# A change to a kernel

A Trainium2 kernel in raw Bass. Each change is traced through the code before it is run; then its result is given, and at the end why.

## The inputs

From the reference program:

~~~python
D_MODEL = 1024
BATCH = 1
SEQ = 256
DEPTH = 2
N_RET_HEADS = 4
RET_HEAD_DIM = 128
RET_WIDTH = N_RET_HEADS * RET_HEAD_DIM
POOL_WINDOWS = (2, 4, 8, 16)
POOL_GROUP_DIM = 128
POOL_WIDTH = len(POOL_WINDOWS) * POOL_GROUP_DIM
MIX_WIDTH = RET_WIDTH + POOL_WIDTH
IN_WIDTH = 4 * RET_WIDTH + POOL_WIDTH
CHUNK = 128
ROPE_BASE = 10000.0
CONV_WIDTH = 31
D_FF = -(-8 * D_MODEL // (3 * 256)) * 256
EPS = 1e-6
N_EVEN = (DEPTH + 1) // 2
N_ODD = DEPTH // 2
N_MIXERS = 2
CONV_WIDTH_2 = 3
HEAD_DIM = 64
N_Q_HEADS = D_MODEL // HEAD_DIM
N_KV_HEADS = 4
GROUP = N_Q_HEADS // N_KV_HEADS
WINDOW = 128
BLOCK = 128
D_FF_2 = ((8 * D_MODEL // 3 + 255) // 256) * 256
QKV_WIDTH = (N_Q_HEADS + 2 * N_KV_HEADS) * HEAD_DIM
N_CONV_LAYERS = (DEPTH + 1) // 2
N_ATTN_LAYERS = DEPTH // 2
_drawn_inputs = setup_inputs
def setup_inputs(seed=0):
    out = dict(first_inputs(seed))
    for name, value in second_inputs(seed + 1).items():
        if name != "x":
            out[name + "_2"] = value
    return out
def setup_inputs(seed=0):
    import zlib
    import numpy as np
    out = dict(_drawn_inputs(seed))
    spreads = {}
    factors = {'conv_b_pw1': 7.315,
     'conv_b_dw': 3.604,
     'conv_ln_b': 7.818,
     'conv_b_pw2': 4.713,
     'attn_q_gain_2': 5.508,
     'attn_k_gain_2': 7.588,
     'attn_sinks_2': 74.83}
    for name, (base, spread) in spreads.items():
        noise = np.random.default_rng([zlib.crc32(name.encode()), seed]).standard_normal(out[name].shape)
        drawn = base * np.exp(spread * noise) if base else spread * noise
        out[name] = __import__('jax').numpy.asarray(drawn.astype(out[name].dtype))
    for name, factor in factors.items():
        out[name] = (out[name] * factor).astype(out[name].dtype)
    return out
~~~

## The kernel

This version passes the check below. Parts that the changes do not touch are left out, as marked.

~~~python
from contextlib import ExitStack
import numpy as np
import concourse.bass as bass
from concourse import mybir
F32 = mybir.dt.float32
F32R = mybir.dt.float32r
I32 = mybir.dt.int32
ALU = mybir.AluOpType
ACT = mybir.ActivationFunctionType
AX = mybir.AxisListType
P = 128
D = 1024
T = 256
KD = D // P
FF = 2816
KF = FF // P
EPS = 1e-6
PIECE = 1024
# ... lines 19 to 44 stand in the diff
P2 = float(np.float32(np.round((TWO_PI - P1) * 2.0**17) / 2.0**17))
P3 = float(np.float32(np.round((TWO_PI - P1 - P2) * 2.0**27) / 2.0**27))
P4 = float(np.float32(TWO_PI - P1 - P2 - P3))
MAGIC = 1.5 * 2.0**23
HALF_PI = float(np.float32(np.pi / 2))
PI_IN = 3.1415925
G_QK, G_V, G_U, G_G, G_MO = 0, 64, 96, 128, 160
G_F0, G_PW1, G_PW2, G_F1 = 224, 752, 880, 944
G_CI, G_CO, G_F2 = 1472, 1664, 1728
G_Q0, G_KV, G_Q1, G_WO, G_F3 = 2256, 2288, 2320, 2352, 2416
TILES = 2944
PIECES = TILES // 8
G_FFN = (G_F0, G_F1, G_F2, G_F3)
UP_TILES = 16 * KF
def _marks():
    at = set(range(7, TILES, 8))
# ... lines 61 to 67 left out
def upto(g):
    assert g in MARKS
    return int(MARKED[g])
def stretch(ap, axis, n):
    shape = list(ap.shape)
    shape.insert(axis, n)
    return ap.unsqueeze(axis).broadcast_to(shape)
def halves(ap):
    return ap.rearrange("p (a b) -> p a b", a=2)
# ... lines 77 to 84 left out
ADD_AT = tally((i, 14 if i == 4 else 7) for i in range(8))
# ... lines 86 to 94 left out
    return KD * i + k + 1
def f_done(s, n):
    return FH_AT[s] + n + 1
UP_BANKS = (0, 1, 6, 2)
PAIRS = (0, 6, 4)
DOWN_BANKS = (3, 7, 6)
OUT_BANKS = (2, 3, 4, 5)
# ... lines 102 to 108 stand in the diff
        order += [("w", p, 0), ("w", p, 1)]
        if p < 6:
            order += [("s", p + 2, 0), ("s", p + 2, 1)]
        order.append(("v", p, 0))
        if p in (1, 2):
            order.append(("t", p + 1, 0))
    free = (0, 1, 6, 7)
    at = {key: free[n % 4] for n, key in enumerate(order)}
    before = {key: order[n - 4] if n >= 4 else None for n, key in enumerate(order)}
    return at, before
ATT_BANK, ATT_BEFORE = att_banks()
class Own:
    def __init__(self, sem):
        self.sem, self.n = sem, 0
    def mark(self, instruction):
# ... lines 124 to 130 stand in the diff
            return ctx.enter_context(nc.sbuf_tensor(name, shape, dt))
        def sem(name):
            return ctx.enter_context(nc.semaphore(name))
        raw_t = sb("raw_t", [P, RAW, CHUNK])
        hi_t = sb("hi_t", [P, RING, PIECE], F32R)
        lo_t = sb("lo_t", [P, RING, PIECE], F32R)
        h = sb("h", [P, KD, T])
        x2 = sb("x2", [P, KD, 2, T], F32R)
        f2 = sb("f2", [P, KF, 2, T], F32R)
        xh, xl, fh, fl = x2[:, :, 0, :], x2[:, :, 1, :], f2[:, :, 0, :], f2[:, :, 1, :]
        cst = sb("cst", [P, NCONST])
        col = sb("col", [P, NCOL])
        row = sb("row", [P, NROW])
        pw = sb("pw", [P, 4, P])
        one = sb("one", [P, P])
        mh = sb("mh", [P, 32])
        rbc = sb("rbc", [P, T])
        rb2 = sb("rb2", [P, T])
        ssum = sb("ssum", [P, T])
        sq = sb("sq", [P, 2, T])
        dg4 = sb("dg", [P, 4, P])
        st = sb("st", [P, 6, 2])
        ssum2 = sb("ssum2", [P, T])
        gg = sb("gg", [P, KD])
        scr = sb("scr", [P, SCR])
        banks = ctx.enter_context(nc.psum_tensor("banks", [P, 8, 512], F32))
        ident = cst[:, C_ID:C_ID + P]
        s_first, s_raw = sem("first"), [sem(f"raw{i}") for i in range(RAW)]
        s_x0, s_x1, s_cst, s_col0, s_col = sem("x0"), sem("x1"), sem("cst"), sem("col0"), sem("col")
        s_row, s_pw, s_pos, s_out = sem("row"), sem("pw"), sem("pos"), sem("out")
        s_hi, s_lo, s_tiles = sem("hi"), sem("lo"), sem("tiles")
        s_h, s_xh, s_xl, s_sq, s_ssum = sem("h"), sem("xh"), sem("xl"), sem("sq"), sem("ssum")
        s_one, s_mh, s_gg = sem("one"), sem("mh"), sem("gg")
        s_col_sums, s_mean, s_pow = sem("col_sums"), sem("mean"), sem("pow")
        s_dg, s_spread, s_rbc = sem("dg"), sem("spread"), sem("rbc")
        s_fh, s_fl = sem("fh"), sem("fl")
        dv, pl = Own(sem("dve_own")), Own(sem("pool_own"))
        def colv(name, i):
            return col[:, COLS[name] + i:COLS[name] + i + 1]
        def scratch(off, n):
            return scr[:, off:off + n]
# ... lines 172 to 180 left out
        def sync_program(e):
            e.dma_start(h[:, 0:2, :], xT[:, 0:2, :]).then_inc(s_x0, 16)
            e.dma_start(raw_t[:, 0, 0:PIECE], w[0, :, 0:PIECE]).then_inc(s_first, 16)
            e.dma_start(h[:, 2:8, :], xT[:, 2:8, :]).then_inc(s_x1, 16)
            e.dma_start(raw_t[:, 0, PIECE:CHUNK], w[0, :, PIECE:CHUNK]).then_inc(s_raw[0], 16)
            e.dma_start(col[:, FIRST_COLS:NCOL], cols[:, FIRST_COLS:NCOL]).then_inc(s_col, 16)
            load_chunk(e, 1)
            e.dma_start(cst[:, :], consts).then_inc(s_cst, 16)
            load_chunk(e, 2)
            e.dma_start(pw[:, :, :], poolw).then_inc(s_pw, 16)
# ... lines 191 to 196 stand in the diff
            e.wait_ge(s_out, 16 * KD)
        def raw_of(p):
            return raw_t[:, p // 2 % RAW, (p % 2) * PIECE:(p % 2 + 1) * PIECE]
        def arrived(e, p):
            if p == 0:
                e.wait_ge(s_first, 16)
            else:
                e.wait_ge(s_raw[p // 2 % RAW], 16 * (p // 2 // RAW + 1))
        def split_hi(e, p):
            arrived(e, p)
            if p >= RING:
                e.wait_ge(s_tiles, upto(8 * (p - RING) + 7))
            e.activation(hi_t[:, p % RING, :], raw_of(p), ACT.Copy).then_inc(s_hi, 1)
        def split_lo(e, p):
            if p >= RING:
                e.wait_ge(s_tiles, upto(8 * (p - RING) + 7))
            e.wait_ge(s_hi, p + 1)
            e.tensor_tensor(lo_t[:, p % RING, :], raw_of(p), hi_t[:, p % RING, :].bitcast(F32),
                            ALU.subtract).then_inc(s_lo, 1)
        hi_next, lo_next = [RING - 1], [RING - 1]
        def hi_to(e, c):
            while hi_next[0] < PIECES and 8 * (hi_next[0] - 4) + 3 <= c:
                split_hi(e, hi_next[0])
                hi_next[0] += 1
        def lo_to(e, c):
            while lo_next[0] < PIECES and 8 * (lo_next[0] - 3) + 3 <= c:
                split_lo(e, lo_next[0])
                lo_next[0] += 1
        def act_xh(e, i, k):
            if i:
                e.wait_ge(s_h, h_done(i, k))
            e.activation(xh[:, k, :], h[:, k, :], ACT.Copy, scale=gain(i, k)).then_inc(s_xh, 1)
        def dve_xl(e, i, k):
            e.wait_ge(s_xh, x_done(i, k))
            e.scalar_tensor_tensor(xl[:, k, :], h[:, k, :], gain(i, k), xh[:, k, :].bitcast(F32), ALU.mult,
                                   ALU.subtract).then_inc(s_xl, 1)
        def act_square(e, i, k):
            two = i == 4
            for n, (dst, by) in enumerate(((ssum, {}), (ssum2, {"scale": colv("fin_g", k)}))[:1 + two]):
                if k == 0:
                    if i and n == 0:
                        e.wait_ge(s_col_sums, i)
                    e.activation(dst[:, :], h[:, 0, :], ACT.Square, **by).then_inc(s_sq, 1)
                else:
                    add = ADD_AT[i] + (k - 1) * (1 + two) + n
                    if add >= 2:
                        e.wait_ge(s_ssum, add - 1)
                    e.activation(sq[:, add % 2, :], h[:, k, :], ACT.Square, **by).then_inc(s_sq, 1)
        def dve_square(e, i, k):
# ... lines 246 to 248 left out
            for n, dst in enumerate((ssum, ssum2)[:1 + two]):
                add = ADD_AT[i] + (k - 1) * (1 + two) + n
                if add > ADD_AT[i] + n:
                    e.wait_ge(s_ssum, add - two)
                e.wait_ge(s_sq, SQ_AT[i] + k * (1 + two) + n + 1)
                e.tensor_tensor(dst[:, :], dst[:, :], sq[:, add % 2, :], ALU.add).then_inc(s_ssum, 1)
# ... lines 255 to 259 left out
        def tile(e, g, dst, k, parts, first, last, arrives=None):
            slot, r = piece(e, g)
            c = slice(r * P, (r + 1) * P)
            if r == 0:
                e.wait_ge(s_hi, g // 8 + 1)
            if arrives:
                e.wait_ge(*arrives[0])
            e.matmul(dst, hi_t[:, slot, c], parts[:, k, 0, :], start=first, stop=False, skip_group_check=True)
            if arrives:
                e.wait_ge(*arrives[1])
            e.matmul(dst, hi_t[:, slot, c], parts[:, k, 1, :], start=False, stop=False, skip_group_check=True)
            if r == 0:
                e.wait_ge(s_lo, g // 8 + 1)
            m = e.matmul(dst, lo_t[:, slot, c], parts[:, k, 0, :], start=False, stop=last, skip_group_check=True)
            if g in MARKS:
                m.then_inc(s_tiles, 1)
        def broad_run(e, g, to, ks, parts, last_k, arrives=None):
# ... lines 277 to 287 stand in the diff
                e.wait_ge(s_lo, at)
            for j in range(n):
                slot, r = piece(e, g + j)
                m = e.matmul(banks[:, to[j], 0:T], lo_t[:, slot, r * P:(r + 1) * P], parts[:, ks[j], 0, :],
                             start=False, stop=ks[j] == last_k, skip_group_check=True)
                assert j == n - 1 or g + j not in MARKS
            if g + n - 1 in MARKS:
                m.then_inc(s_tiles, 1)
        def strip(e, g, dsts, k, first, last, arrives=None):
            slot, r = piece(e, g)
            c = slice(r * P, (r + 4) * P)
            for i in range(2):
# ... lines 300 to 302 left out
                if arrives and i == 0:
                    e.wait_ge(*arrives[0])
                e.matmul(dsts[i], xh[:, k, t], hi_t[:, slot, c], start=first, stop=False, skip_group_check=True)
                if arrives and i == 0:
                    e.wait_ge(*arrives[1])
# ... lines 308 to 311 left out
            if g + 3 in MARKS:
                m.then_inc(s_tiles, 1)
        def x_of(i, k):
            return (s_xh, x_done(i, k)), (s_xl, x_done(i, k))
        def f_of(s, n):
            return (s_fh, f_done(s, n)), (s_fl, f_done(s, n))
        def plain(e, dst, lhs, rhs, start=True, stop=True):
            return e.matmul(dst, lhs, rhs, start=start, stop=stop, skip_group_check=True)
        def pe_col_sums(e, i):
            ps = banks[:, rms_bank(i), :]
            e.wait_ge(s_ssum, squares_in(i))
            for n, sums in enumerate((ssum, ssum2)[:2 if i == 4 else 1]):
                for a in range(2):
                    m = plain(e, ps[:, 2 * n + a:2 * n + a + 1], sums[:, a * P:(a + 1) * P], one[:, 0:1])
            m.then_inc(s_col_sums, 1)
# ... lines 327 to 332 left out
        def pool_pow(e, i):
            e.wait_ge(s_mean, i + 1)
            e.tensor_tensor(st[:, 1, :], st[:, 0, :], mh[:, 0:2], ALU.pow).then_inc(s_pow, 1)
        def dve_dg(e, i):
            e.wait_ge(s_pow, i + 1)
            for n in range(4 if i == 4 else 2):
                src = st[:, 3 if i == 4 and n < 2 else 1, n % 2:n % 2 + 1]
                e.tensor_scalar(dg4[:, n, :], ident, src, None, ALU.mult).then_inc(s_dg, 1)
        def pe_spread(e, i):
            n = 4 if i == 4 else 2
            e.wait_ge(s_dg, DG_AT[i] + n)
            plain(e, banks[:, rms_bank(i), 0:n * P], one[:, :],
                  dg4[:, 0:n, :].rearrange("p a b -> p (a b)")).then_inc(s_spread, 1)
        def dve_rbc(e, i):
            e.wait_ge(s_spread, RBC_AT[i] + 1)
            e.tensor_copy(rbc[:, :], banks[:, rms_bank(i), 0:T]).then_inc(s_rbc, 1)
# ... lines 349 to 351 left out
        s_ring = [scratch(1536 + n * T, T) for n in range(2)]
        m_ring = [scratch(2048 + n * T, T) for n in range(2)]
        b_ring = [scratch(2560 + n * 512, 512) for n in range(2)]
        def pair_of(u, half):
            return banks[:, PAIRS[u % 3]:PAIRS[u % 3] + 2, half * T:(half + 1) * T]
        def pe_ffn(e, f):
# ... lines 358 to 364 stand in the diff
                for t in range(2):
                    if u == 2 and t == 0:
                        pe_col_sums(e, i)
                    broad_run(e, g0 + 16 * u + 8 * t, [PAIRS[u % 3] + t] * KD, range(KD), x2, KD - 1)
                    if u == 2 and t == 1:
                        pe_spread(e, i)
            for n in range(KD):
                if n >= 3:
                    e.wait_ge(s_h, h_done(i + 1, n - 3))
                bank, k = DOWN_BANKS[n % 3], 0
# ... lines 375 to 383 stand in the diff
            def gate(u):
                e.wait_ge(s_silu, KF * f + u + 1)
                e.tensor_tensor(m_ring[u % 2], s_ring[u % 2], t_ring[u % 3][:, T:2 * T], ALU.mult).then_inc(s_gated, 1)
            def low(u):
                e.wait_ge(s_fh, f_done(s, u))
                e.tensor_tensor(fl[:, u, :], m_ring[u % 2], fh[:, u, :].bitcast(F32), ALU.subtract).then_inc(s_fl, 1)
            def add(u):
                e.wait_ge(s_side, KF * f + u + 1)
                e.tensor_tensor(halves(t_ring[u % 3]), pair_of(u, 0), halves(b_ring[u % 2]), ALU.add).then_inc(s_up, 1)
# ... lines 393 to 399 left out
            for u in range(KF):
# ... lines 401 to 404 left out
                both = halves(t_ring[u % 3])
                e.wait_ge(s_up, KF * f + u + 1)
                e.tensor_tensor(both, both, stretch(rbc[:, :], 1, 2), ALU.mult).then_inc(s_scaled, 1)
# ... lines 408 to 415 left out
            for n in range(KD):
                c = g0 + UP_TILES + KF * (n + 1)
                lo_to(e, c)
                e.wait_ge(s_tiles, upto(c - 1))
# ... lines 420 to 422 left out
                e.tensor_tensor(h[:, n, :], ps[:, T:2 * T], h[:, n, :], ALU.add).then_inc(s_h, 1)
# ... lines 424 to 430 left out
        def act_ffn(e, f):
            i, g0, s = 2 * f + 1, G_FFN[f], 2 * f + 1
            def high(u):
                e.wait_ge(s_gated, KF * f + u + 1)
                e.activation(fh[:, u, :], m_ring[u % 2], ACT.Copy).then_inc(s_fh, 1)
            def side(u):
                e.wait_ge(s_tiles, upto(g0 + 16 * max(u, 1) + 15))
                if u >= 2:
                    e.wait_ge(s_up, KF * f + u - 1)
                e.activation(halves(b_ring[u % 2]), pair_of(u, 1), ACT.Copy).then_inc(s_side, 1)
# ... lines 441 to 470 left out
        def pe_out_block(e, s, g0, n_outer, order, j, n):
            dst = banks[:, OUT_BANKS[j // 2], (j % 2) * T:(j % 2 + 1) * T]
# ... lines 473 to 481 left out
        def dve_out(e, s, g0, n_outer, bias=None):
# ... lines 483 to 487 left out
            for pair in range(4):
# ... lines 489 to 492 left out
                if bias is None:
                    both = h[:, 2 * pair:2 * pair + 2, :]
# ... lines 495 to 664 left out
        def act_retention(e):
# ... lines 666 to 682 left out
            for half in range(2):
                e.wait_ge(s_pp, half + 1)
                for a in range(2):
                    gi = 2 * half + a
                    e.activation(fh[:, 4 + gi, :], banks[:, 6 + half, a * T:(a + 1) * T], ACT.Copy,
                                 scale=colv("pool_s", gi)).then_inc(s_fh, 1)
# ... lines 689 to 696 left out
        def dve_retention(e):
# ... lines 698 to 744 left out
            for pr in range(2):
                e.wait_ge(s_pv, pr + 1)
                e.tensor_copy(oT[:, 2 * pr:2 * pr + 2, :], halves(banks[:, pr, :])).then_inc(s_oT, 1)
            for half in range(2):
                e.wait_ge(s_fh, f_done(0, 2 * half + 1))
                for a in range(2):
                    gi = 2 * half + a
                    e.scalar_tensor_tensor(fl[:, 4 + gi, :], banks[:, 6 + half, a * T:(a + 1) * T], colv("pool_s", gi),
                                           fh[:, 4 + gi, :].bitcast(F32), ALU.mult, ALU.subtract).then_inc(s_fl, 1)
            for pr in range(2):
                lo_to(e, G_MO + 4 + 8 * pr)
                e.wait_ge(s_mu, pr + 1)
                both = oT[:, 2 * pr:2 * pr + 2, :]
                e.scalar_tensor_tensor(both, halves(banks[:, pr, :]), -1.0 / P, both, ALU.mult, ALU.add).then_inc(s_d, 1)
            lo_to(e, G_MO + 20)
            e.wait_ge(s_var, 1)
            e.tensor_scalar(gst[:, 0:8], banks[:, 6, 0:8], 1.0 / P, EPS, ALU.mult, ALU.add).then_inc(s_gmean, 1)
# ... lines 762 to 767 left out
            def low(hd):
                e.wait_ge(s_fh, f_done(0, 4 + hd))
                e.tensor_tensor(fl[:, hd, :], oT[:, hd, :], fh[:, hd, :].bitcast(F32), ALU.subtract).then_inc(s_fl, 1)
            for pr in range(2):
                e.wait_ge(s_gsp, pr + 1)
                e.wait_ge(s_osq, pr + 1)
                both = oT[:, 2 * pr:2 * pr + 2, :]
# ... lines 775 to 783 left out
        def pool_retention(e):
# ... lines 785 to 787 left out
            at = 0
            e.wait_ge(s_cst, 16)
            for gi in range(4):
                e.wait_ge(s_u, gi // 2 + 1)
                cur = up[:, gi, :]
                for s in range(gi + 1):
                    sh = 1 << s
                    low = 2 * sh - 1
                    dst = wide[at % 2]
                    if read[at % 2]:
                        e.wait_ge(s_y, read[at % 2])
                    e.wait_ge(pl.sem, pl.n)
                    pl.mark(e.tensor_tensor(dst[:, low:UPW], cur[:, low:UPW], cur[:, low - sh:UPW - sh], ALU.add))
                    read[at % 2] = 0
                    cur = dst
                    at += 1
                e.wait_ge(pl.sem, pl.n)
                e.tensor_tensor(cur[:, 16:32], cur[:, 16:32], cst[:, C_COR + 16 * gi:C_COR + 16 * gi + 16],
                                ALU.mult).then_inc(s_win, 1)
# ... lines 807 to 973 stand in the diff
        US = 8 + T
        su_r = [scratch(n * US, US) for n in range(2)]
        S0 = 2 * US
        sb_r = [scratch(S0 + n * T, T) for n in range(2)]
        sc_r = [scratch(S0 + 2 * T + n * T, T) for n in range(2)]
        sy_r = [scratch(S0 + 4 * T + n * T, T) for n in range(2)]
# ... lines 980 to 1001 left out
        def pe_short_spread(e):
            e.wait_ge(s_dg, DG_AT[4] + 4)
            plain(e, banks[:, RMS_BANK, :], one[:, :], dg4[:, :, :].rearrange("p a b -> p (a b)")).then_inc(s_spread, 1)
        def short_c(u):
            return G_CI + max(24 * (u // 2) + (16, 24)[u % 2], 48)
        def act_short(e):
            for u in range(16):
                j = u // 2
                hi_to(e, short_c(u))
                if u % 2 == 0:
# ... lines 1012 to 1014 left out
                    e.activation(sy_r[j % 2], su_r[j % 2][:, 6:6 + T], ACT.Copy, scale=colv("w_c3", j)).then_inc(s_stap, 1)
                else:
                    hi_to(e, short_c(u) + 3)
                    e.wait_ge(s_sgate, j + 1)
                    e.activation(fh[:, j, :], sc_r[j % 2], ACT.Copy).then_inc(s_fh, 1)
        def dve_short(e):
# ... lines 1021 to 1028 left out
            e.tensor_tensor(rb2[:, :], rbc[:, :], rbc[:, :], ALU.mult).then_inc(s_rbc, 1)
            e.wait_ge(s_rbc, RBC_AT[4] + 1)
            for u in range(16):
# ... lines 1032 to 1036 left out
                if u % 2 == 0:
# ... lines 1038 to 1043 left out
                    y, ub = sy_r[j % 2], su_r[j % 2]
                    e.wait_ge(s_stap, j + 1)
                    n = dv.mark(e.scalar_tensor_tensor(y, ub[:, 7:7 + T], colv("w_c3", 8 + j), y, ALU.mult, ALU.add))
                    e.wait_ge(dv.sem, n)
                    e.scalar_tensor_tensor(y, ub[:, 8:8 + T], colv("w_c3", 16 + j), y, ALU.mult, ALU.add).then_inc(s_sy, 1)
# ... lines 1049 to 1113 left out
        def pe_project(e, g0, dst, i, middle=None):
# ... lines 1115 to 1208 left out
        def act_attention(e):
            def q_square(c, a):
                src = qn[:, a, c * 512:(c + 1) * 512]
# ... lines 1212 to 1226 left out
            for half in range(2):
                e.wait_ge(s_tk, half + 1)
                e.activation(kT[:, 2 * half:2 * half + 2, :], halves(banks[:, 5 + half, :]), ACT.Copy,
                             scale=colv("k_g", 0)).then_inc(s_kT, 1)
# ... lines 1231 to 1256 left out
        def dve_attention(e):
# ... lines 1258 to 1266 left out
            def q_normed(c, a):
                src, r = heads(qn[:, a, c * 512:(c + 1) * 512]), r2[:, 16 * a:16 * a + 16]
# ... lines 1269 to 1435 left out
def kernel(**inputs):
# ... lines 1437 to 1469 left out
    parts += [flat(mixed(tiles(c_in[:, 0:1024]), tiles(c_in[:, 2048:3072]), tiles(c_in[:, 1024:2048]))),
              outer(a["conv_w_out_2"][0], range(8), N_SHORT)]
    parts += ffn(gu2[0][:, 0:2816], gu2[0][:, 2816:], a["ffn_w_down_2"][0])
    parts += [flat(strips(qkv[:, 0:512])), flat(strips(qkv[:, 1024:1536])), flat(strips(qkv[:, 512:1024])), outer(a["attn_w_o_2"][0], range(8), N_ATT)]
    parts += ffn(gu2[1][:, 0:2816], gu2[1][:, 2816:], a["ffn_w_down_2"][1])
    w = _np.concatenate(parts, axis=1)
# ... lines 1476 to 1487 stand in the diff
    rows = _np.ascontiguousarray(_np.broadcast_to(a["attn_sinks_2"], (128, NROW)))
    pos = _np.ascontiguousarray(_np.broadcast_to(a["positions"].reshape(1, 256), (128, 256)))
    xT = _np.ascontiguousarray(a["x"][0].T.reshape(8, 128, 256).transpose(1, 0, 2))
    poolw = _np.ascontiguousarray(a["pool_w"][0].transpose(1, 0, 2))
    c = _np.zeros((128, NCONST), _np.float32)
    c[:, C_ID:C_ID + 128] = _np.eye(128)
    i = _np.arange(128)[:, None]
    j = _np.arange(256)[None, :]
    for hd in range(4):
        lg = _np.log1p(-(2.0 ** (-5.0 - hd)))
        c[:, C_DEC + 256 * hd:C_DEC + 256 * hd + 256] = _np.where(
            j >= i, _np.exp(lg * _np.maximum(j - i, 0)), 0.0) * 128.0 ** -0.5
    dist = i + 128 - j
    far = _np.where((dist >= 0) & (dist < 128), -dist, -1e33)
    c[:, C_NEG:C_NEG + 384] = _np.concatenate([far[:, 128:256], far], axis=1)
# ... lines 1503 to 1514 stand in the diff
~~~

## The check

Each version is built for the chip and then run in the instruction-level simulator with its race detector on. The run must end, and the outputs must be finite and agree with the reference within bounds. A version can fail by a data race, a semaphore race, a deadlock, NaN or inf, wrong values, a read of memory that it has not written, or a refusal by the build. The simulator fills memory that was never written with NaN and refuses most reads of bytes that still belong to an earlier tile. The race detector takes semaphore waits and drains, with what follows from them, as order. Queue order serves between TensorE's matmuls and transposes, except in the row-tile case below; on another engine it does not order a compute instruction's write after an earlier compute instruction's read, whatever the distance. It also counts as data races, when nothing orders them, two engines on one PSUM bank and 32-partition quadrant, reads included; two matmuls from different row tiles of one tiling mode into one bank and quadrant; and two Pool instructions in which different Q7 cores both read or both write the same 16 partitions, the cores being counted from each operand's start partition. A wait on an engine's compute instruction covers its earlier compute instructions. Most reads of SBUF or PSUM bytes last written under another tensor's name are refused, padding included.

## Change 1, to the kernel above

~~~diff
--- before.py
+++ after.py
@@ -19,26 +19,24 @@
 CHUNK = 2 * PIECE
 RAW = 3
 RING = 6
-SCR = 12032
-TAPS = (13, 13, 13, 13, 13, 13, 16, 18)
+SCR = 12288
 WIDE = 2
 WARM_START = 14
 N_RET = 5
 N_CONF = 4
 N_SHORT = 4
 N_ATT = 6
-DIAGS = 24
 COLS = {}
 _at = 0
 for _name, _n in (("mix_g", 16), ("inv", 1), ("sgn", 1), ("ffn_g", 16), ("fin_g", 8), ("ret_g", 4), ("pool_s", 4), ("b_pw1", 16),
-                  ("w_dw", 31 * 8), ("b_dw", 8), ("ln_g", 8), ("ln_b", 8), ("b_pw2", 8), ("w_c3", 24),
+                  ("w_dw", 256), ("b_dw", 8), ("ln_g", 8), ("ln_b", 8), ("b_pw2", 8), ("w_c3", 24),
                   ("mix2_g", 16), ("ffn2_g", 16), ("q_g", 1), ("k_g", 1)):
     COLS[_name] = _at
     _at += _n
 NCOL = _at
 FIRST_COLS = 18
-C_ID, C_DEC, C_NEG, C_COR = 0, 128, 128 + 1024, 1536
-NCONST = 1600
+C_ID, C_DEC, C_NEG, C_COR, C_MASK = 0, 128, 128 + 1024, 1536, 1600
+NCONST = 1632
 NROW = 16
 TWO_PI = 2.0 * np.pi
 P1 = 6.28125
@@ -102,7 +100,7 @@
 SHORT_BANKS = (0, 1, 6, 2, 3, 4)
 RMS_BANK = 7
 def rms_bank(i):
-    return 2 if i % 2 else RMS_BANK
+    return 2 if i % 2 or i == 2 else RMS_BANK
 def att_banks():
     order = []
     for p in range(8):
@@ -124,7 +122,7 @@
         instruction.then_inc(self.sem, 1)
         self.n += 1
         return self.n
-def model_kernel(nc, w, poolw, xT, pos, cols, rows, consts, out):
+def model_kernel(nc, w, poolw, xT, pos, cols, rows, consts, shifts, out):
     ctx = ExitStack()
     with ctx:
         def sb(name, shape, dt=F32):
@@ -191,6 +189,8 @@
             e.dma_start(row[:, :], rows).then_inc(s_row, 16)
             for c in range(RAW, w.shape[0]):
                 load_chunk(e, c)
+                if 0 <= c - G_PW1 // 16 - 5 < KD:
+                    load_stack(e, c - G_PW1 // 16 - 5)
             for n in range(KD):
                 e.wait_ge(s_h, h_done(8, n))
                 e.dma_start(out[:, n, :], h[:, n, :]).then_inc(s_out, 16)
@@ -277,11 +277,11 @@
             n, at = len(to), g // 8 + 1
             if g % 8 == 0:
                 e.wait_ge(s_hi, at)
-            if arrives:
-                e.wait_ge(*arrives[0])
-                e.wait_ge(*arrives[1])
             for j in range(n):
                 slot, r = piece(e, g + j)
+                if arrives and (j == 0 or ks[j] != ks[j - 1]):
+                    e.wait_ge(*arrives(ks[j])[0])
+                    e.wait_ge(*arrives(ks[j])[1])
                 e.matmul(halves(banks[:, to[j], :]), hi_t[:, slot, r * P:(r + 1) * P], parts[:, ks[j], :, :],
                          start=ks[j] == 0, stop=False, skip_group_check=True)
             if g % 8 == 0:
@@ -358,7 +358,7 @@
             i, g0, s = 2 * f + 1, G_FFN[f], 2 * f + 1
             for k in range(KD):
                 both = [PAIRS[v] + t for v in range(WIDE) for t in range(2)]
-                broad_run(e, g0 + 4 * k, both, [k] * 4, x2, KD - 1, x_of(i, k))
+                broad_run(e, g0 + 4 * k, both, [k] * 4, x2, KD - 1, lambda k: x_of(i, k))
             for u in range(WIDE, KF):
                 if u >= len(PAIRS):
                     e.wait_ge(s_up, KF * f + u - len(PAIRS) + 1)
@@ -375,9 +375,8 @@
                 while k < KF:
                     g = g0 + UP_TILES + KF * n + k
                     to = min(KF, k + 8 - g % 8)
-                    if n == 0 and to == KF:
-                        to = max(k, KF - 2) if k < KF - 2 else k + 1
-                    broad_run(e, g, [bank] * (to - k), range(k, to), f2, KF - 1, f_of(s, to - 1) if n == 0 else None)
+                    broad_run(e, g, [bank] * (to - k), range(k, to), f2, KF - 1,
+                              (lambda k: f_of(s, k)) if n == 0 else None)
                     k = to
         def dve_ffn(e, f):
             i, g0, s = 2 * f + 1, G_FFN[f], 2 * f + 1
@@ -807,167 +806,260 @@
                 read[(at - 1) % 2] = gi + 1
             e.wait_ge(s_gmean, 1)
             e.tensor_tensor(gst[:, 8:16], gst[:, 0:8], mh[:, 0:8], ALU.pow).then_inc(s_gpow, 1)
-        UC = 32 + T
-        u_r = [scratch(n * UC, UC) for n in range(3)]
-        C0 = 3 * UC
+        US_C, NU = 288, 3
+        u_r = [scratch(n * US_C, US_C) for n in range(NU)]
+        C0 = NU * US_C
         ct_r = [scratch(C0 + n * 512, 512) for n in range(2)]
         cs_r = [scratch(C0 + 1024 + n * T, T) for n in range(2)]
         C1 = C0 + 1024 + 2 * T
         dw = scratch(C1, 8 * T).rearrange("p (a b) -> p a b", a=8)
         C2 = C1 + 8 * T
-        acc2 = [scratch(C2 + n * T, T) for n in range(2)]
-        C3 = C2 + 2 * T
-        dsq = scratch(C3, 8 * T).rearrange("p (a b) -> p a b", a=8)
-        C4 = C3 + 8 * T
-        dgr = [scratch(C4 + n * P, P) for n in range(DIAGS)]
-        assert C4 + DIAGS * P <= SCR
-        TAP_BANKS, MU_BANK, VAR_BANK = (3, 4), 5, 6
-        DIAG_AT = [sum(TAPS[:u]) for u in range(KD + 1)]
-        s_cpad, s_cup, s_sig, s_cu, s_diag, s_tap = sem("cpad"), sem("cup"), sem("sig"), sem("cu"), sem("diag"), sem("tap")
-        s_dw, s_cmu, s_cen, s_csq, s_cfold, s_cvar = sem("dw"), sem("cmu"), sem("cen"), sem("csq"), sem("cfold"), sem("cvar")
+        NQ = 4
+        dsq = scratch(C2, NQ * T).rearrange("p (a b) -> p a b", a=NQ)
+        sum_q = scratch(C2 + NQ * T, T)
+        C3 = C2 + (NQ + 1) * T
+        NS = 3
+        stack = [scratch(C3 + n * 4 * US_C, 4 * US_C) for n in range(NS)]
+        C4 = C3 + NS * 4 * US_C
+        diags = [scratch(C4 + n * PIECE, PIECE).rearrange("p (a b c) -> p a b c", a=4, b=8) for n in range(NS)]
+        assert C4 + NS * PIECE <= SCR
+        cb = pw[:, :, :].rearrange("p a b -> p (a b)")
+        shift, sum_d = ssum2[:, :], rb2[:, :]
+        mask = cst[:, C_MASK:C_MASK + 32]
+        CPAIRS = (0, 6, 4)
+        CONV_BANKS, STAT_BANK, NORM_BANK = (3, 2), 6, 7
+        s_cpad, s_cside, s_cup, s_cscaled, s_sig = sem("cpad"), sem("cside"), sem("cup"), sem("cscaled"), sem("sig")
+        s_cu, s_stack, s_diag, s_conv, s_dw = sem("cu"), sem("stack"), sem("diag"), sem("conv"), sem("dw")
+        s_cpart, s_shift, s_csq, s_sums, s_cstat = sem("cpart"), sem("shift"), sem("csq"), sem("sums"), sem("cstat")
         s_cmean, s_cpow, s_cdg, s_csp, s_cn, s_cz = sem("cmean"), sem("cpow"), sem("cdg"), sem("csp"), sem("cn"), sem("cz")
+        s_cen, s_run, s_kept = sem("cen"), sem("run"), sem("kept")
+        def c_pair(u, half):
+            return banks[:, CPAIRS[u % 3]:CPAIRS[u % 3] + 2, half * T:(half + 1) * T]
+        def load_stack(e, u):
+            e.wait_ge(s_cu, u + 1)
+            by_row = bass.AP(shifts, u * 32 * 4 * US_C, [[US_C, 4], [4 * US_C, 32], [1, US_C]])
+            e.dma_start(by_row, u_r[u % NU]).then_inc(s_kept, 16)
+            if u >= NS:
+                e.wait_ge(s_conv, u - NS + 1)
+            e.wait_ge(s_kept, 16 * (u + 1))
+            again = bass.AP(shifts, u * 32 * 4 * US_C, [[1, 4], [4 * US_C, 32], [1, 4 * US_C - 3]])
+            e.dma_start(stack[u % NS][:, 0:4 * US_C - 3], again).then_inc(s_stack, 16)
         def pe_conformer(e):
             for u in range(KD):
-                if u >= len(UP_BANKS):
-                    e.wait_ge(s_cup, u - len(UP_BANKS) + 1)
+                if u >= len(CPAIRS):
+                    e.wait_ge(s_cup, u - len(CPAIRS) + 1)
+                if u == 1:
+                    pe_col_sums(e, 2)
+                if u == 2:
+                    pe_spread(e, 2)
                 for t in range(2):
-                    for k in range(KD):
-                        c = 16 * u + 8 * t + k
-                        if c == 10:
-                            pe_col_sums(e, 2)
-                        if c == 20:
-                            pe_spread(e, 2)
-                        tile(e, G_PW1 + c, banks[:, UP_BANKS[u % 4], t * T:(t + 1) * T], k, x2, k == 0, k == KD - 1,
-                             x_of(2, k) if c < KD else None)
-                if u >= 2:
-                    pe_conv_mean(e, u - 2)
-                if u >= 1:
-                    pe_taps(e, u - 1)
-            pe_conv_mean(e, 6)
-            pe_taps(e, 7)
-            pe_conv_mean(e, 7)
-            ps = banks[:, VAR_BANK, :]
-            for j in range(4):
-                e.wait_ge(s_csq, j // 2 + 1)
-                for a in range(2):
-                    plain(e, ps[:, a:a + 1], dsq[:, j, a * P:(a + 1) * P], one[:, 0:1], j == 0 and a == 0, False)
-            e.wait_ge(s_cfold, 1)
-            for a in range(2):
-                m = plain(e, ps[:, a:a + 1], dsq[:, 4, a * P:(a + 1) * P], one[:, 0:1], False, True)
-            m.then_inc(s_cvar, 1)
-            e.wait_ge(s_cdg, 2)
-            plain(e, banks[:, RMS_BANK, 0:T], one[:, :], dg4[:, 0:2, :].rearrange("p a b -> p (a b)")).then_inc(s_csp, 1)
+                    broad_run(e, G_PW1 + 16 * u + 8 * t, [CPAIRS[u % 3] + t] * KD, range(KD), x2, KD - 1,
+                              (lambda k: x_of(2, k)) if u == 0 and t == 0 else None)
+                if u == 3:
+                    pe_conv(e, 0)
+                    pe_conv(e, 1)
+                if u == 5:
+                    e.wait_ge(s_dw, 2)
+                    plain(e, banks[:, CONV_BANKS[1], 0:T], one[:, :], dw[:, 0, :], True, False)
+                    plain(e, banks[:, CONV_BANKS[1], 0:T], one[:, :], dw[:, 1, :], False, True).then_inc(s_cpart, 1)
+                    pe_conv(e, 2)
+                    e.wait_ge(s_shift, 1)
+                    pe_conv(e, 3)
+            for u in range(4, KD):
+                pe_conv(e, u)
+            ps = banks[:, STAT_BANK, :]
+            e.wait_ge(s_sums, 2)
+            pe_stat(e, ps[:, 0:2], sum_d, True, False)
+            pe_stat(e, ps[:, 2:4], sum_q, False, False)
+            e.wait_ge(s_dw, KD)
+            pe_stat(e, ps[:, 0:2], dw[:, 7, :], False, True)
+            e.wait_ge(s_csq, 7)
+            pe_stat(e, ps[:, 2:4], dsq[:, 7 % NQ, :], False, True).then_inc(s_cstat, 1)
+            ps = banks[:, NORM_BANK, :]
+            for n in range(2):
+                e.wait_ge(s_cdg, n + 1)
+                plain(e, ps[:, n * T:(n + 1) * T], one[:, :],
+                      dg4[:, 2 * n:2 * n + 2, :].rearrange("p a b -> p (a b)")).then_inc(s_csp, 1)
             pe_out_blocks(e, 2, G_PW2, N_CONF, range(KD), 0, 8 * N_CONF)
             pe_out_rest(e, 2, G_PW2, N_CONF, range(KD))
-        def pe_taps(e, u):
+        def pe_stat(e, dst, src, start, stop):
+            for a in range(2):
+                m = plain(e, dst[:, a:a + 1], src[:, a * P:(a + 1) * P], one[:, 0:1], start and a == 0, stop)
+            return m
+        def pe_conv(e, u):
+            e.wait_ge(s_diag, u + 1)
+            e.wait_ge(s_stack, 16 * (u + 1))
             if u >= 2:
                 e.wait_ge(s_dw, u - 1)
-            e.wait_ge(s_cu, u + 1)
-            ub, ps = u_r[u % 3], banks[:, TAP_BANKS[u % 2], :]
-            for k in range(TAPS[u]):
-                e.wait_ge(s_diag, DIAG_AT[u] + k + 1)
-                plain(e, ps[:, 0:T], dgr[(DIAG_AT[u] + k) % DIAGS], ub[:, 2 + k:2 + k + T], k == 0,
-                      k == TAPS[u] - 1).then_inc(s_tap, 1)
-        def pe_conv_mean(e, u):
-            e.wait_ge(s_dw, u + 1)
-            m = plain(e, banks[:, MU_BANK, 0:T], one[:, :], dw[:, u, :], u == 0, u == KD - 1)
-            if u == KD - 1:
-                m.then_inc(s_cmu, 1)
+            for m in range(8):
+                for g in range(4):
+                    out_g = banks[32 * g:32 * g + 32, CONV_BANKS[u % 2], 0:T]
+                    last = plain(e, out_g, diags[u % NS][:, g, m, :], stack[u % NS][:, g * US_C + 4 * m:g * US_C + 4 * m + T], m == 0, m == 7)
+            last.then_inc(s_conv, 1)
         def act_conformer(e):
+            def squares(first, n):
+                if first == 0:
+                    e.wait_ge(s_cen, 1)
+                else:
+                    e.wait_ge(s_dw, first + 1)
+                if first >= NQ:
+                    e.wait_ge(s_run, 2 * max(1, first - NQ))
+                e.activation(dsq[:, first % NQ:first % NQ + n, :], dw[:, first:first + n, :], ACT.Square).then_inc(s_csq, 1)
             for u in range(KD):
-                c = G_PW1 + max(16 * (u + 1), 20)
+                c = G_PW1 + 16 * (u + 1)
                 hi_to(e, c)
-                e.wait_ge(s_cup, u + 1)
+                e.wait_ge(s_tiles, upto(c - 1))
+                if u:
+                    e.wait_ge(s_cup, u)
+                e.activation(halves(cb), c_pair(u, 1), ACT.Copy).then_inc(s_cside, 1)
+                hi_to(e, c + 3)
+                for v in ((), (0, 1))[u == 1] if u < 2 else (u,):
+                    e.wait_ge(s_cscaled, v + 1)
+                    if v >= 2:
+                        e.wait_ge(s_cu, v - 1)
+                    e.activation(cs_r[v % 2], ct_r[v % 2][:, T:2 * T], ACT.Sigmoid,
+                                 bias=colv("b_pw1", 8 + v)).then_inc(s_sig, 1)
+                if u == 5:
+                    hi_to(e, c + 11)
+                    squares(0, 2)
+                    squares(2, 1)
+                    squares(3, 1)
+            hi_to(e, G_PW2)
+            for u in range(4, KD):
+                squares(u, 1)
+            e.activation(cs_r[0][:, 0:1], cs_r[0][:, 0:1], ACT.Silu)
+            e.wait_ge(s_cstat, 1)
+            for j in range(KD):
+                if j == 4:
+                    hi_to(e, G_PW2 + 20)
+                e.wait_ge(s_cn, j + 1)
+                if j >= NQ:
+                    e.wait_ge(s_fl, f_done(2, j - NQ))
+                e.activation(dsq[:, j % NQ, :], dw[:, j, :], ACT.Silu, scale=colv("ln_g", j),
+                             bias=colv("ln_b", j)).then_inc(s_cz, 1)
+                e.wait_ge(s_cz, j + 1)
+                e.activation(fh[:, j, :], dsq[:, j % NQ, :], ACT.Copy).then_inc(s_fh, 1)
+        def dve_conformer(e):
+            def add(u):
+                e.wait_ge(s_cside, u + 1)
                 if u >= 2:
                     e.wait_ge(s_cu, u - 1)
-                e.activation(cs_r[u % 2], ct_r[u % 2][:, T:2 * T], ACT.Sigmoid, bias=colv("b_pw1", 8 + u)).then_inc(s_sig, 1)
-                for k in range(TAPS[u]):
-                    n = DIAG_AT[u] + k
-                    if n >= DIAGS:
-                        e.wait_ge(s_tap, n - DIAGS + 1)
-                    e.activation(dgr[n % DIAGS], ident, ACT.Copy, scale=colv("w_dw", 8 * k + u)).then_inc(s_diag, 1)
-            hi_to(e, G_PW2)
-            for a in range(4):
-                e.wait_ge(s_cen, a + 1)
-                e.activation(dsq[:, 2 * a:2 * a + 2, :], dw[:, 2 * a:2 * a + 2, :], ACT.Square).then_inc(s_csq, 1)
-            e.wait_ge(s_cvar, 1)
-            for a in range(4):
-                if a == 2:
-                    hi_to(e, G_PW2 + 20)
-                for j in (2 * a, 2 * a + 1):
-                    e.wait_ge(s_cn, a + 1)
-                    e.activation(dsq[:, j, :], dw[:, j, :], ACT.Silu, scale=colv("ln_g", j),
-                                 bias=colv("ln_b", j)).then_inc(s_cz, 1)
-                    e.wait_ge(s_cz, j + 1)
-                    e.activation(fh[:, j, :], dsq[:, j, :], ACT.Copy).then_inc(s_fh, 1)
-        def dve_conformer(e):
-            lo_to(e, G_PW1 + 10)
+                e.tensor_tensor(halves(ct_r[u % 2]), c_pair(u, 0), halves(cb), ALU.add).then_inc(s_cup, 1)
+            def scale(u):
+                both = halves(ct_r[u % 2])
+                e.wait_ge(s_cup, u + 1)
+                e.tensor_tensor(both, both, stretch(rbc[:, :], 1, 2), ALU.mult).then_inc(s_cscaled, 1)
+            def glu(u):
+                e.wait_ge(s_cpad, 1)
+                e.wait_ge(s_sig, u + 1)
+                e.wait_ge(s_cscaled, u + 1)
+                if u >= NU:
+                    e.wait_ge(s_kept, 16 * (u - NU + 1))
+                e.scalar_tensor_tensor(u_r[u % NU][:, 30:30 + T], ct_r[u % 2][:, 0:T], colv("b_pw1", u), cs_r[u % 2],
+                                       ALU.add, ALU.mult).then_inc(s_cu, 1)
+            def diagonals(u):
+                if u >= NS:
+                    e.wait_ge(s_conv, u - NS + 1)
+                by_tap = col[:, COLS["w_dw"] + 32 * u:COLS["w_dw"] + 32 * u + 32]
+                e.tensor_tensor(diags[u % NS].rearrange("p a b c -> p (a b) c"), stretch(mask, 1, 32), stretch(by_tap, 2, 32),
+                                ALU.mult).then_inc(s_diag, 1)
+            def take(u):
+                ps = banks[:, CONV_BANKS[u % 2], 0:T]
+                e.wait_ge(s_conv, u + 1)
+                if u < 2:
+                    e.tensor_scalar(dw[:, u, :], ps, colv("b_dw", u), None, ALU.add).then_inc(s_dw, 1)
+                else:
+                    e.scalar_tensor_tensor(dw[:, u, :], ps, colv("b_dw", u), shift, ALU.add, ALU.subtract).then_inc(s_dw, 1)
+            def gather(u, at, last=False):
+                e.wait_ge(s_dw, u + 1)
+                n = [e.tensor_tensor(sum_d, sum_d, dw[:, u, :], ALU.add)]
+                e.wait_ge(s_csq, at)
+                n.append(e.tensor_tensor(sum_q, sum_q, dsq[:, u % NQ, :], ALU.add))
+                for m in n:
+                    m.then_inc(s_sums if last else s_run, 1)
+            lo_to(e, G_PW1 + 16)
             dve_mean(e, 2)
+            add(0)
             dve_dg(e, 2)
-            lo_to(e, G_PW1 + 20)
+            diagonals(0)
+            lo_to(e, G_PW1 + 32)
+            add(1)
             dve_rbc(e, 2)
-            for u in range(KD):
-                c = G_PW1 + max(16 * (u + 1), 20)
+            scale(0)
+            scale(1)
+            diagonals(1)
+            glu(0)
+            glu(1)
+            for u in range(2, KD):
+                c = G_PW1 + 16 * (u + 1)
                 lo_to(e, c)
-                e.wait_ge(s_tiles, upto(G_PW1 + 16 * u + 15))
-                e.tensor_tensor(halves(ct_r[u % 2]), halves(banks[:, UP_BANKS[u % 4], :]), stretch(rbc[:, :], 1, 2),
-                                ALU.mult).then_inc(s_cup, 1)
-                if u >= 1:
-                    dve_chains(e, u - 1)
-                e.wait_ge(s_sig, u + 1)
-                if u == 0:
-                    e.wait_ge(s_cpad, 3)
-                if u >= 3:
-                    e.wait_ge(s_tap, DIAG_AT[u - 2])
-                e.scalar_tensor_tensor(u_r[u % 3][:, 32:UC], ct_r[u % 2][:, 0:T], colv("b_pw1", u), cs_r[u % 2], ALU.add,
-                                       ALU.mult).then_inc(s_cu, 1)
+                add(u)
+                scale(u)
+                lo_to(e, c + 3)
+                glu(u)
+                if u not in (5, 7):
+                    diagonals(u)
+                if u == 3:
+                    take(0)
+                    take(1)
+                if u == 5:
+                    e.wait_ge(s_cpart, 1)
+                    e.tensor_scalar(shift, banks[:, CONV_BANKS[1], 0:T], 1.0 / (2 * P), None, ALU.mult).then_inc(s_shift, 1)
+                    e.wait_ge(s_shift, 1)
+                    e.tensor_tensor(dw[:, 0:2, :], dw[:, 0:2, :], stretch(shift, 1, 2), ALU.subtract).then_inc(s_cen, 1)
+                    lo_to(e, c + 11)
+                    e.wait_ge(s_cen, 1)
+                    e.tensor_tensor(sum_d, dw[:, 0, :], dw[:, 1, :], ALU.add).then_inc(s_run, 1)
+                    e.wait_ge(s_csq, 1)
+                    e.tensor_tensor(sum_q, dsq[:, 0, :], dsq[:, 1, :], ALU.add).then_inc(s_run, 1)
+                    take(2)
+                    diagonals(5)
+                    take(3)
+                    for v in (2, 3):
+                        e.wait_ge(s_run, 2 * (v - 1))
+                        gather(v, v)
             lo_to(e, G_PW2)
-            dve_chains(e, KD - 1)
-            e.wait_ge(s_cmu, 1)
-            for a in range(4):
-                both = dw[:, 2 * a:2 * a + 2, :]
-                e.scalar_tensor_tensor(both, stretch(banks[:, MU_BANK, 0:T], 1, 2), -1.0 / D, both, ALU.mult,
-                                       ALU.add).then_inc(s_cen, 1)
-            e.wait_ge(s_csq, 4)
-            n = dv.mark(e.tensor_tensor(dsq[:, 4:6, :], dsq[:, 4:6, :], dsq[:, 6:8, :], ALU.add))
+            for u in range(4, KD - 1):
+                take(u)
+                if u == 4:
+                    diagonals(7)
+                e.wait_ge(s_run, 2 * (u - 1))
+                gather(u, u, u == KD - 2)
+            take(KD - 1)
+            ps = banks[:, STAT_BANK, :]
+            e.wait_ge(s_cstat, 1)
+            n = dv.mark(e.tensor_scalar(st[:, 2:4, :], ps[:, 0:4].rearrange("p (a b) -> p a b", a=2), 1.0 / D, None, ALU.mult))
             e.wait_ge(dv.sem, n)
-            e.tensor_tensor(dsq[:, 4, :], dsq[:, 4, :], dsq[:, 5, :], ALU.add).then_inc(s_cfold, 1)
-            e.wait_ge(s_cvar, 1)
-            e.tensor_scalar(st[:, 0, :], banks[:, VAR_BANK, 0:2], 1.0 / D, EPS, ALU.mult, ALU.add).then_inc(s_cmean, 1)
+            n = dv.mark(e.tensor_tensor(st[:, 4, :], st[:, 2, :], st[:, 2, :], ALU.mult))
+            e.wait_ge(dv.sem, n)
+            e.scalar_tensor_tensor(st[:, 0, :], st[:, 3, :], EPS, st[:, 4, :], ALU.add, ALU.subtract).then_inc(s_cmean, 1)
             e.wait_ge(s_cpow, 1)
-            for n in range(2):
-                e.tensor_scalar(dg4[:, n, :], ident, st[:, 1, n:n + 1], None, ALU.mult).then_inc(s_cdg, 1)
-            e.wait_ge(s_csp, 1)
-            for a in range(4):
-                both = dw[:, 2 * a:2 * a + 2, :]
-                e.tensor_tensor(both, stretch(banks[:, RMS_BANK, 0:T], 1, 2), both, ALU.mult).then_inc(s_cn, 1)
-                if a == 2:
+            n = dv.mark(e.tensor_tensor(st[:, 5, :], st[:, 2, :], st[:, 1, :], ALU.mult))
+            for a in range(2):
+                m = e.tensor_scalar(dg4[:, a, :], ident, st[:, 1, a:a + 1], None, ALU.mult)
+            m.then_inc(s_cdg, 1)
+            e.wait_ge(dv.sem, n)
+            for a in range(2):
+                m = e.tensor_scalar(dg4[:, 2 + a, :], ident, st[:, 5, a:a + 1], None, ALU.mult)
+            m.then_inc(s_cdg, 1)
+            ps = banks[:, NORM_BANK, :]
+            for j in range(KD):
+                if j == 4:
                     lo_to(e, G_PW2 + 20)
-                for j in (2 * a, 2 * a + 1):
-                    e.wait_ge(s_fh, f_done(2, j))
-                    e.tensor_tensor(fl[:, j, :], dsq[:, j, :], fh[:, j, :].bitcast(F32), ALU.subtract).then_inc(s_fl, 1)
-        def dve_chains(e, u):
-            ub = u_r[u % 3]
-            acc, last = [dw[:, u, :], acc2[u % 2]], [0, 0]
-            e.wait_ge(s_cu, u + 1)
-            for n, k in enumerate(range(TAPS[u], 31)):
-                src, wk = ub[:, 2 + k:2 + k + T], colv("w_dw", 8 * k + u)
-                if n == 0:
-                    last[0] = dv.mark(e.tensor_scalar(acc[0], src, wk, colv("b_dw", u), ALU.mult, ALU.add))
-                elif n == 1:
-                    last[1] = dv.mark(e.tensor_scalar(acc[1], src, wk, None, ALU.mult))
-                else:
-                    e.wait_ge(dv.sem, last[n % 2])
-                    last[n % 2] = dv.mark(e.scalar_tensor_tensor(acc[n % 2], src, wk, acc[n % 2], ALU.mult, ALU.add))
-            e.wait_ge(dv.sem, max(last))
-            n = dv.mark(e.tensor_tensor(acc[0], acc[0], acc[1], ALU.add))
-            e.wait_ge(dv.sem, n)
-            e.wait_ge(s_tap, DIAG_AT[u + 1])
-            e.tensor_tensor(dw[:, u, :], banks[:, TAP_BANKS[u % 2], 0:T], dw[:, u, :], ALU.add).then_inc(s_dw, 1)
+                e.wait_ge(s_csp, 1)
+                n = dv.mark(e.tensor_tensor(dw[:, j, :], ps[:, 0:T], dw[:, j, :], ALU.mult))
+                e.wait_ge(s_csp, 2)
+                e.wait_ge(dv.sem, n)
+                e.tensor_tensor(dw[:, j, :], dw[:, j, :], ps[:, T:2 * T], ALU.subtract).then_inc(s_cn, 1)
+                if j:
+                    low(e, j - 1)
+            low(e, KD - 1)
+        def low(e, j):
+            e.wait_ge(s_fh, f_done(2, j))
+            e.tensor_tensor(fl[:, j, :], dsq[:, j % NQ, :], fh[:, j, :].bitcast(F32), ALU.subtract).then_inc(s_fl, 1)
         def pool_conformer(e):
             e.wait_ge(s_fl, f_done(1, KF - 1))
-            for n in range(3):
-                e.memset(u_r[n][:, 0:32], 0.0).then_inc(s_cpad, 1)
+            e.memset(scr[:, 0:NU * US_C], 0.0).then_inc(s_cpad, 1)
             pool_pow(e, 2)
             e.wait_ge(s_cmean, 1)
             e.tensor_tensor(st[:, 1, :], st[:, 0, :], mh[:, 0:2], ALU.pow).then_inc(s_cpow, 1)
@@ -1476,12 +1568,14 @@
     w = _np.ascontiguousarray(w.reshape(128, -1, CHUNK).transpose(1, 0, 2))
     def column(v):
         return _np.asarray(v).reshape(-1, 128).T
+    taps = _np.concatenate([a["conv_w_dw"][0], _np.zeros((1, 1024), _np.float32)])
+    taps = taps.reshape(8, 4, 8, 4, 32).transpose(1, 4, 2, 3, 0).reshape(128, 256)
     f = _np.float32(10000.0) ** (-_np.arange(64, dtype=_np.float32) / _np.float32(64))
     inv = _np.concatenate([f, f])[:, None]
     sgn = _np.where(_np.arange(128) < 64, -1.0, 1.0).astype(_np.float32)[:, None]
     cols = _np.ascontiguousarray(_np.concatenate([
         column(a["mixer_norm_g"]), inv, sgn, column(a["ffn_norm_g"]), column(a["final_norm_g"]), column(a["ret_norm_g"]),
-        column(a["pool_scale"]), column(a["conv_b_pw1"]), column(a["conv_w_dw"][0]), column(a["conv_b_dw"]),
+        column(a["pool_scale"]), column(a["conv_b_pw1"]), taps, column(a["conv_b_dw"]),
         column(a["conv_ln_g"]), column(a["conv_ln_b"]), column(a["conv_b_pw2"]), column(a["conv_w_2"][0]),
         column(a["norm_mixer_2"]), column(a["norm_ffn_2"]),
         _np.tile(a["attn_q_gain_2"].T, (2, 1)), _np.tile(a["attn_k_gain_2"].T, (2, 1))], axis=1))
@@ -1503,12 +1597,14 @@
     for g in range(4):
         wnd = 2 << g
         c[:, C_COR + 16 * g:C_COR + 16 * g + 16] = wnd / _np.minimum(_np.arange(16) + 1, wnd)
+    c[:, C_MASK:C_MASK + 32] = _np.tile(_np.eye(32), (4, 1))
     nc = _bacc.Bacc("TRN2", target_bir_lowering=False, num_devices=1)
     arrays = {"w": w, "poolw": poolw, "xT": xT, "pos": pos, "cols": cols, "rows": rows, "consts": c}
     aps = [nc.dram_tensor(n, v.shape, _mybir.dt.from_np(v.dtype), kind="ExternalInput").ap()
            for n, v in arrays.items()]
     out = nc.dram_tensor("out", (128, 8, 256), _mybir.dt.float32, kind="ExternalOutput").ap()
-    model_kernel(nc, *aps, out)
+    shifts = nc.dram_tensor("shifts", (8, 32, 4, 288), _mybir.dt.float32, kind="Internal")
+    model_kernel(nc, *aps, shifts, out)
     r = _run(nc, [arrays], core_ids=[0])
     got = _np.asarray(r.results[0]["out"])
     return _np.ascontiguousarray(got.transpose(1, 0, 2).reshape(1024, 256).T)[None]
~~~

### Trace

**Step 1. Hunks in order.**
- Constants: SCR 12288; `w_dw` 256 columns; `C_MASK`, NCONST 1632.
- `rms_bank(2)` becomes bank 2.
- `shifts`, a DRAM tensor (8, 32, 4, 288), is added.
- `sync_program` calls `load_stack` after chunks 60 to 67.
- `broad_run` takes `arrives` as a function of k; both FFN callers follow.
- The conformer is rewritten: three-slot `u_r`, `stack` and `diags`; `cb` on `pw`, `shift` on `ssum2`, `sum_d` on `rb2`; banks 0/1, 6/7, 4/5 for pairs, 3/2 for the convolution, 6 for statistics, 7 for normalisation; new semaphores `s_stack`, `s_kept`, `s_csp` counted to 2, and others.
- Host: taps permuted, mask filled, `shifts` declared Internal.

**Step 2. Space.** In scr: C0 = 864, C1 = 2400, C2 = 4448, C3 = 5728, C4 = 9184, end 12256, which is at most 12288. Per partition the printed tensors give 73728 (raw, hi, lo) + 8192 + 16384 + 45056 + 6528 + 1648 + 64 + 2048 + 512 + 128 + 3072 + 2048 + 2048 + 48 + 1024 + 32 + 49152 = 211712 bytes, against about 212,800. It fits as far as printed; lines 172 to 180 are left out.

**Step 3. Do the shifted copies give the convolution?** `by_row` sends partition a\*32+b to offset a\*288 + b\*1152. `again` reads s + b\*1152 + c into partition s\*32+b. So that partition holds the rows of channels b, 32+b, 64+b, 96+b, shifted by s. The matmul for group g, step m reads from `g * US_C + 4 * m`, so it applies tap 4m+s. The taps transpose gives (s, b, u, g, m), matching `32*u + 8*g + m`. The largest column read is 864+28+256 = 1148 of 1149 written. Data starts at 30, so tap k sees position t-30+k, as the old `2 + k` against 32 did. Tap 31 has weight zero and reaches column 286, zeroed by the memset of 0:864. The values are right.

**Step 4. Column tiles.** The four outputs start at partitions 0, 32, 64, 96 with K = 128, so they are column tiles of one row tile, in separate quadrants. `m == 0` starts each quadrant separately. The PSUM page's rule that `first_mm` clears bank × written quadrants keeps them apart.

**Step 5. Deadlock through the sync queue?** Chunk 60 needs pieces 114 and 115 split, and `load_stack(0)` needs `glu(0)`, early on DVE. Chunk 63 needs low piece 121, reached at `lo_to(c + 3)` with u = 3 (947 = 8\*118+3), before `diagonals(3)` waits for conv 0. `load_stack(5)` waits for conv 2, which PE runs at u = 5 after `s_dw` 2. Piece 127, wanted by ACT at c+11, is in chunk 63, loaded before `load_stack(3)`. No cycle is seen.

**Step 6. Run sums.** `s_run` is 2 after the first pair, 4 and 6 after gathers 2 and 3, 8 and 10 after 4 and 5; gather 6 posts `s_sums` 2. Squares 6 wait for 4 and squares 7 for 6, covering slots 2 and 3. `s_csq` reaches 7 at channel block 7, as PE expects. These agree.

**Step 7. `s_kept`.** Each `by_row` is followed on the same sequencer by `e.wait_ge(s_kept, 16 * (u + 1))` before the next `by_row`. Only one such DMA is in flight, so 16 means block 0 and nothing else. This closes, and it also orders `again` after the DRAM write.

**Step 8. `s_stack`, by the same test.** `e.dma_start(stack[u % NS]..., again).then_inc(s_stack, 16)` is the last line of `load_stack(u)`, and no wait on `s_stack` stands on sync. What stands between the stack DMA of 0 and that of 1?
- `load_chunk(61)`, on raw slot reuse. Its waits are unseen, but the slot's users are the splits of chunk 58, which depend on tiles of pieces up to 111.
- `s_cu` 2, from `glu(1)`, which needs no stack.
- `s_kept` 32, from the second `by_row`.
- `u >= NS` is false for 1 and 2, so `s_conv` is not waited for.

The only readers of `s_stack` are `pe_conv(u)` lines, and conv 0 comes on PE after u = 3's tiles. Stack DMAs 0, 1 and 2 can thus all be issued on one semaphore before PE's first wait on it.

PE then waits for `16 * (u + 1)` = 16. Sixteen may be made of some of block 0's increments and some of block 1's. The DMA page of the Trainium skill says completion is not FIFO per issuing engine and asks for one semaphore per in-flight slot. The earlier `by_row` wait for block 1 is on `s_kept`, and likely does not count as showing the 16 of `s_stack`. The check takes waits and drains, with what follows from them, as order. The wait in `pe_conv(0)` can therefore be met by different increments. For stack 3, `s_conv` 1 follows conv 0, but that comes too late for blocks 0 to 2.

**Step 9. Bank 2 and the pairs.** `dve_rbc(2)` precedes `diagonals(1)` on DVE, and conv 1 waits for `s_diag` 2, so bank 2 is free. ACT reads half 1 of a pair and DVE half 0 after `s_cside`. Bank 6 for statistics follows `s_sums` 2, after `add(7)`. These are ordered.

**Step 10. Bank 7 in the normalisation.** PE's loop does `e.wait_ge(s_cdg, n + 1)`, then a matmul into `ps[:, n * T:(n + 1) * T]`, marking `s_csp`. DVE waits only `e.wait_ge(s_csp, 1)` before reading `ps[:, 0:T]`. The second matmul waits for `s_cdg` 2, which DVE posts before that read, so the matmul writes columns 256 to 511 of bank 7 with nothing ordering it against the read. The PSUM page counts a matmul write and a VectorE read of one bank and quadrant as colliding even at disjoint columns. This is a second fault, a bank race, later in the run.

**Step 11. Remaining places.** `cb` is rewritten after `s_cup` u. `u_r` reuse waits for `s_kept`. `diags` and `stack` reuse wait for `s_conv`. `dsq` slots under Silu wait for `s_cstat`, then for `s_fl`. The FFN `arrives` lambda waits per k, at least as strong per matmul.

**Step 12. Weighing.** Two faults do not depend on luck of schedule: the shared `s_stack` at conv 0, and the bank 7 overlap at the end of the conformer. The shared count is met first, so a semaphore race is the forecast, with a data race as the runner-up should the detector take DMAs of one queue as ordered.

Verdict before the run: it fails with a semaphore race (chance of passing: 12 in 100).

### Result

The version failed with a semaphore race.

~~~text
SemaphoreRace: SP (I-222) increments semaphore 169:stack from 16 to 32 and is not ordered after PE (I-8389)'s wait for it >= 16, which can be met by SP (I-215) (incremented it to 16) and also by this update: on hardware the wait may pass after either.
~~~

## Trying a fix

Step 8 found it: SP (I-222) is stack DMA 1, SP (I-215) stack DMA 0, and PE (I-8389) waits in `pe_conv(0)` for 16. SP must see each `s_stack` total before the next stack DMA. Step 10's bank 7 overlap is mended as well.

~~~diff
--- before.py
+++ after.py
@@ -843,4 +843,6 @@
                 e.wait_ge(s_conv, u - NS + 1)
             e.wait_ge(s_kept, 16 * (u + 1))
+            if u:
+                e.wait_ge(s_stack, 16 * u)
             again = bass.AP(shifts, u * 32 * 4 * US_C, [[1, 4], [4 * US_C, 32], [1, 4 * US_C - 3]])
             e.dma_start(stack[u % NS][:, 0:4 * US_C - 3], again).then_inc(s_stack, 16)
@@ -1047,7 +1049,6 @@
                 if j == 4:
                     lo_to(e, G_PW2 + 20)
-                e.wait_ge(s_csp, 1)
+                e.wait_ge(s_csp, 2)
                 n = dv.mark(e.tensor_tensor(dw[:, j, :], ps[:, 0:T], dw[:, j, :], ALU.mult))
-                e.wait_ge(s_csp, 2)
                 e.wait_ge(dv.sem, n)
                 e.tensor_tensor(dw[:, j, :], dw[:, j, :], ps[:, T:2 * T], ALU.subtract).then_inc(s_cn, 1)
~~~

Stack DMA u now starts only after `s_stack` has reached 16 * u, so its increments follow those that PE's earlier wait counted. The wait depends only on a DMA already issued, so it adds no cycle. Both bank 7 matmuls finish before DVE reads, and `s_cdg` 2 precedes that wait. No semaphore or space is added. A fault in left-out lines or in the rewritten conformer could still show. Chance of passing: 80 in 100.

The patched version passed the check.

The run confirms that the reported race is gone. It does not prove the bank 7 hunk, which no run tested alone, and the patched version was not run on a chip. The patch cures the fault, but gives up the overlap of the first product's read with the second bank 7 matmul. The try's "SP must see each `s_stack` total" is too strong: one semaphore per `stack` slot would also do, as `s_conv` orders the reuse.

## Why change 1 failed

The message reports this rule broken: an increment that a wait did not count, but that can help meet it in place of a counted one, has to be ordered after that wait, or after the increments that it counted. The DMA page of the Trainium skill warns of such sharing between two DMAs in flight. Before the change no stack DMA existed, and the taps read `u_r` under `s_cu`. The page reports stale reads on trn2 in one test program where two DMAs in flight shared one semaphore. Whether this kernel's timing shows it is not run.

The trace in hindsight. Step 8 decided it.

Step 3 is false in "The largest column read is 864+28+256 = 1148": the last index is 864+28+255 = 1147.

Step 1 is false in "after chunks 60 to 67": `G_PW1` is 752, so `G_PW1 // 16 + 5` is 52 and the calls follow chunks 52 to 59. The chunk numbers in steps 5 and 8 are therefore 8 too high, the piece numbers 16 too high, and 947 should be 819; the orders argued there stand. Step 1 also lists `s_csp` as new, but the version before the change had it.

Step 11 is false in "at least as strong per matmul": the first down-projection block waited for `f_of(s, to - 1)` before its whole run and now waits for its own k. That is weaker, but it covers the operand read.

Steps 2, 5 and 8 leaned partly on left-out lines (other tensors, `load_chunk`). Step 12's doubt whether queued DMAs count as ordered is settled for the increments of stack DMAs 0 and 1 on `s_stack`: they did not.

Step 10's bank 7 race was not reported by any run. The patched version closes it by waiting for `s_csp` 2 before the first read, so the pass does not show whether the detector would have reported it.

To carry over. When a change issues several DMAs on one semaphore, check for each wait that every increment it does not count is ordered after that wait, or after the increments it counts. For a ring of slots filled ahead, a semaphore per slot does this where each slot's reuse is ordered after the wait on its earlier fill, and so does a wait for the earlier DMA before the next is issued.
